# A change to a kernel

A Trainium2 kernel in raw Bass. Each change is traced through the code before it is run; then its result is given, and at the end why.

## The inputs

From the reference program:

~~~python
D_MODEL = 1024
BATCH = 1
SEQ = 128
DEPTH = 2
DEC_BATCH = 1
DEC_SEQ = 256
PAST_LEN = 128
GRID_W = 64
HEAD_DIM = 64
NA_HEADS = 4
NA_WIN_H = 8
NA_WIN_W = 16
MLA_HEADS = 6
MLA_Q_RANK = 256
MLA_KV_RANK = 128
MLA_NOPE_DIM = 64
MLA_ROPE_DIM = 32
MLA_V_DIM = 64
MLA_QK_DIM = MLA_NOPE_DIM + MLA_ROPE_DIM
SWA_HEADS = 6
SWA_KV_HEADS = 2
SWA_WINDOW = 128
ROPE_BASE = 10000.0
Q_BLOCK = 128
N_EXPERTS = 16
N_EXPERT_GROUPS = 4
EXPERTS_PER_GROUP = N_EXPERTS // N_EXPERT_GROUPS
TOP_K = 2
D_EXPERT = 512
RMS_EPS = 1e-6
N_MOD = 6
NA_IN = 3 * NA_HEADS * HEAD_DIM
MLA_IN = MLA_Q_RANK + MLA_KV_RANK + MLA_ROPE_DIM
SWA_IN = (SWA_HEADS + 2 * SWA_KV_HEADS) * HEAD_DIM
IN_WIDTH = NA_IN + MLA_IN + SWA_IN
MIX_WIDTH = NA_HEADS * HEAD_DIM + MLA_HEADS * MLA_V_DIM + SWA_HEADS * HEAD_DIM
kernel_name = "hybrid_prefix_flow_trunk_step"
~~~

## The kernel

This version passes the check below. Parts that the changes do not touch are left out, as marked.

~~~python
from contextlib import ExitStack
import numpy as np
import concourse.bass as bass
from concourse import mybir
F32 = mybir.dt.float32
F32R = mybir.dt.float32r
BF16 = mybir.dt.bfloat16
I32 = mybir.dt.int32
ALU = mybir.AluOpType
ACT = mybir.ActivationFunctionType
AX = mybir.AxisListType
P = 128
D = 1024
KT = D // P
DEPTH = 2
TP = 128
TS = 256
T = TP + TS
NT = T // P
# ... lines 20 to 24 left out
MH, QR, KR, ND, RD, VD = 6, 256, 128, 64, 32, 64
QKD = ND + RD
SH, SKV = 6, 2
SWIN = 128
NE, NG, EPG, TOPK = 16, 4, 4, 2
# ... lines 30 to 37 left out
BIG = 2048.0
# ... lines 39 to 43 left out
PASSES = NT
# ... lines 45 to 62 left out
CONST = {}
# ... lines 64 to 66 left out
    CONST[_n] = (_at, _w)
    _at += _w
CONST_W = _at
KEPT_W = CONST_W - 2 * TS
# ... lines 71 to 107 left out
    put("before", np.tile((e[None, :] < e[:, None]).astype(np.float32).reshape(1, 16), (P, 1)))
# ... lines 109 to 156 left out
    at, signalled, busy, where = 0, [0] * NB, [None] * NB, {}
# ... lines 158 to 166 left out
        before = {busy[k] for k in taken if busy[k] is not None}
# ... lines 168 to 174 left out
STEPS = [(pair, t) for pair in PAIR_ORDER for t in range(NT)]
# ... lines 176 to 180 left out
def heads(pair):
    return (("na", (2 * pair, 2 * pair + 1)) if pair < 2 else ("mla", (2 * pair - 4, 2 * pair - 3)) if pair < 5
            else ("swa", (pair - 5, pair - 2)))
# ... lines 184 to 192 left out
def build(nc, A, C_dram, O):
    with ExitStack() as ctx:
        def sb(name, shape, dt=F32):
            return ctx.enter_context(nc.sbuf_tensor(name, shape, dt))
        def both(name, shape, halves=False):
            with ExitStack() as first:
                plain = first.enter_context(nc.sbuf_tensor(name, shape, F32))
            if not halves:
                return plain, sb(name + "_r", shape, F32R)
            with ExitStack() as first:
                rounded = first.enter_context(nc.sbuf_tensor(name + "_r", shape, F32R))
            return plain, rounded, sb(name + "_h", shape[:-1] + [2 * shape[-1]], BF16)
        def sem(name):
            return ctx.enter_context(nc.semaphore(name))
        ring, ring_r = zip(*(both(f"ring{i}", [P, CW]) for i in range(SLOTS)))
        cst = sb("cst", [P, KEPT_W])
        zT = sb("zT", [P, KT, T])
        hT, hT_r, hT_h = both("hT", [P, KT, T], halves=True)
        vT = sb("vT", [P, 2, P])
        modT = sb("modT", [P, DEPTH, 48, 2])
        gain = sb("gain", [P, 2, KT, 2])
        sil = sb("sil", [P, 3, 16])
        sil32 = sb("sil32", [P, KT, 32])
        arow = sb("arow", [P, 512])
        identb, onesb, trib, iotab = (sb(name, [P, P], BF16) for name in ("identb", "onesb", "trib", "iotab"))
        swab = sb("swab", [P, 2 * TS], BF16)
        sinks = sb("sinks", [P, DEPTH, SH])
        ns = sb("ns", [P, 6, NT])
        st = sb("st", [P, 4, 6, 2])
        nsink = sb("nsink", [P, DEPTH, 3, 2])
# ... lines 223 to 228 stand in the diff
        gsl = sb("gsl", [P, NE])
        gcol = sb("gcol", [P, 2])
        wqb = sb("wqb", [P, 2, MH * QKD])
        wkvb = sb("wkvb", [P, MH * (ND + VD)])
        WORK = 16384
        work, work_r, work_h = both("work", [P, WORK], halves=True)
        at = [0]
        def carve(n, base=None, src=work):
            if base is not None:
                at[0] = base
            a = at[0]
            at[0] += n
            assert at[0] <= WORK, at[0]
            return src[:, 2 * a:2 * at[0]] if src is work_h else src[:, a:a + n]
        def c3(v, a):
            return v.rearrange("p (a b) -> p a b", a=a)
        xrows = c3(carve(NT * D, 0), NT)
        vecs = c3(carve(2 * P), 2)
        swaf = carve(2 * TS)
        qna = c3(carve(2 * T, 0), 2)
        kna = c3(carve(2 * TK), 2)
        vna = c3(carve(4 * NAH * HD), 4)
        kpeT = carve(TK)
        mq_at = at[0]
        mq = c3(carve(MH * T), MH)
        mk_at = at[0]
        mk = c3(carve(MH * TK), MH)
        mv = c3(carve(4 * MH * VD), 4)
        swq = c3(carve(3 * T), 3)
        swk = carve(TK)
        swv = c3(carve(4 * SKV * HD), 4)
        bm_at = at[0]
        bm = c3(carve(2 * NAH * TS), 2 * NAH)
        pr_at = at[0]
        o_low_at = pr_at - (KT - 1) * T
# ... lines 264 to 270 stand in the diff
        in_hi = [c3(carve(P * KT // 2, 3840 + i * P * KT // 2, src=work_r), KT // 2) for i in range(2)]
        x_high = [carve(T, src=work_r) for _ in range(2)]
        assert at[0] <= mk_at
        carve(0, mk_at + 2 * NAH * TS)
        x_high += [carve(T, src=work_r) for _ in range(KT - 2)]
# ... lines 276 to 279 left out
        sqm = c3(carve(3 * T), 3)
        out_hi = [c3(carve(P * KT // 2, i * P * KT // 2, src=work_r), KT // 2) for i in range(2)]
        o_high = [carve(T, (mq_at if i < 6 else P * KT - 6 * T) + T * i, src=work_r) for i in range(KT)]
        o_low = [carve(T, o_low_at + T * i if i < KT - 1 else 2 * D + KT * 48, src=work_r) for i in range(KT)]
        assert o_low_at + T * (KT - 1) <= pr_at
        cq = c3(carve(2 * T, pr_at), 2)
        ropet = c3(carve(2 * TS), 2)
        ckvT = carve(TK)
        bpad = carve(TW)
        swq_sw, swk_sw = hT[:, 3:6, 0:TS], arow[:, 0:TS]
        rows_o = hT[:, 6:8, :].rearrange("p a b -> p (a b)")[:, 0:4 * P + RD]
        grow = c3(carve(2 * D, 0), 2)
        xs_hi, xs_lo = (c3(carve(D, src=work_r), KT) for _ in range(2))
        ysb = c3(carve(2 * D), 2)
        sa = carve(DE)
        aT_hi, aT_lo = (c3(carve(DE, src=work_r), 4) for _ in range(2))
        yl_at = at[0]
        w_hi = c3(carve(2 * CW, src=work_r), 2)
# ... lines 298 to 300 left out
        wr32 = c3(carve(KT * 32, 2 * D), KT)
        onehot = hT_h.rearrange("p k t -> p (k t)").rearrange("p (b t e s) -> p b t e s", b=NG, t=NT, e=EPG)
        hrow = [grow[:, 0, :], grow[:, 1, :], carve(D, 2 * D)]
        rlog = carve(T)
        rw = c3(carve(12 * 48, 6 * D + DE), 12)
        cmp1 = carve(192).rearrange("p (g j i) -> p g j i", j=4, i=4)
        cmp2 = carve(192).rearrange("p (g j i) -> p g j i", j=4, i=4)
# ... lines 308 to 314 stand in the diff
        ident, ones = cv("ident"), cv("ones")
        hscr = nc.dram_tensor("hscr", [T, D], F32, kind="Internal").ap()
        yscr = nc.dram_tensor("yscr", [TOPK * T, D], F32, kind="Internal").ap()
        bscr = nc.dram_tensor("bscr", [DEPTH * NAH * DRS, GW * TW], F32, kind="Internal").ap()
        bmscr = nc.dram_tensor("bmscr", [P, DEPTH, 2 * NAH * TS], F32, kind="Internal").ap()
# ... lines 320 to 323 left out
        bX, bG, bU, bA, bY = banks[0:2], banks[2], banks[3], banks[4], banks[5:7]
        bS = (bY[1], bY[0], bA, bY[1])
# ... lines 326 to 369 left out
        s_kpr = sem("s_kpr")
# ... lines 371 to 407 left out
        s_y = sem("s_y")
        s_ys = sem("s_ys")
        s_sc = [sem(f"s_sc{i}") for i in range(2)]
        s_yl = [sem(f"s_yl{i}") for i in range(3)]
        s_ysum = sem("s_ysum")
        s_gfin = sem("s_gfin")
        s_fsq = sem("s_fsq")
        s_out = sem("s_out")
# ... lines 416 to 421 stand in the diff
        s_evac = [sem(f"s_evac{b}") for b in range(NB)]
        def wait(eng, s, v):
            if isinstance(v, int) and v <= 0:
                return
# ... lines 426 to 431 left out
        def fill_begin(j):
            for b, n in JOB[j][2]:
                nc.tensor.wait_ge(s_evac[b], n)
            return bank(j)
        def filled(j, ins):
            ins.then_inc(s_fill[JOB[j][0]], 1)
# ... lines 438 to 462 left out
        def sel(cond):
            return slice(TP, T) if cond == 0 else slice(0, TP)
        def further_passes(eng, most, run, skip, p=1):
            with eng.If(most > P * p):
                run(p)
                if p + 1 < PASSES:
                    further_passes(eng, most, run, skip, p + 1)
            with eng.Else():
                skip(p, PASSES - p)
# ... lines 472 to 474 left out
            return pos % SLOTS, pos // SLOTS
        def moe_land(l, p, slot, use):
            if p == 0:
                return s_land[slot], landed(l, MOE_AT[l] + SLOTS * use + slot)[1]
# ... lines 479 to 484 stand in the diff
                return first + (kind if e == 0 else MOE_CH - 1)
            return 3 * e - 1 + kind + first
        def gathers(l, p):
            return (s_g, [l * k for k in G_PASS]) if p == 0 else (s_gf[l, p], [0, 0])
        def scatters(l, p):
            return (s_sc, l * SC_PASS) if p == 0 else (s_scf[l, p], 0)
# ... lines 491 to 495 left out
        def ring_after_experts(sp, slot, n):
            s, back = ((s_gu, 1), (s_y, 2), (s_gd, 0), (s_gu, 0), (s_y, 1), (s_y, 0))[slot]
            sp.wait_ge(s, n * NE - back)
# ... lines 499 to 502 left out
        def _(sp):
            sp.dma_start(cst[:, 0:2 * P], C_dram[:, 0:2 * P]).then_inc(s_const, 16)
            for t in range(NT):
                src = A["x_prompt"][0] if t == 0 else A["x_sample"][0, (t - 1) * P:t * P, :]
                sp.dma_start(xrows[:, t, :], src).then_inc(s_x[t], 16)
            def chunk(l, k, parts):
                slot = k % SLOTS
                if k >= SLOTS:
                    is_filled(sp, last_reader(l, k - SLOTS))
                elif l > 0:
                    if k == 4:
                        sp.wait_ge(s_yl[NT - 1], 16 * l)
                    ring_after_experts(sp, slot, PASSES * (l - 1) + 1)
                for dst, src in parts(ring[slot][:]):
                    sp.dma_start(dst, src).then_inc(s_land[slot], 16)
# ... lines 518 to 548 left out
            for l in range(DEPTH):
                w_in = (cols(A["w_in"][l], 0, 512), cols(A["w_in"][l], 512, 512), in_tail(l), in_swq(l))
                for k, (kind, *x) in enumerate(STREAM[l]):
                    if (l, k) == (0, len(ADA_FIRST) + 1):
                        sp.dma_start(cst[:, 2 * P:], C_dram[:, 2 * P:KEPT_W]).then_inc(s_const2, 16)
                        sp.dma_start(swaf, C_dram[:, KEPT_W:CONST_W]).then_inc(s_swaf, 16)
# ... lines 555 to 560 left out
                def load(l, p, slot, use, w, e):
                    src = w[l, e] if isinstance(e, int) else w[l, bass.ds(e, 1)].rearrange("a p n -> (a p) n")
                    sp.dma_start(ring[slot][:], src).then_inc(moe_land(l, p, slot, 0)[0], 16)
                def stream(p):
                    n = PASSES * l + p
                    def before(slot):
                        if p == 0:
                            is_filled(sp, last_reader(l, MOE_AT[l] - SLOTS + slot))
                        else:
                            ring_after_experts(sp, slot, n)
                    before(0)
                    load(l, p, 0, 0, wg_d, 0)
                    before(1)
                    load(l, p, 1, 0, wu_d, 0)
                    def step(i, u):
                        e = 2 * i + 1 + u
                        for kind, (w, s, back) in enumerate(((wg_d, s_gd, 1), (wu_d, s_gu, 1), (wd_d, s_y, 2))):
                            slot, use = place(u, kind)
                            if isinstance(i, int) and i == 0 and use == 0:
                                before(slot)
                            elif isinstance(i, int) and i == 0:
                                sp.wait_ge((s_gd, s_gu)[slot], n * NE + 1)
                            else:
                                sp.wait_ge(s, e + n * NE - back)
                            load(l, p, slot, use, w, e - (kind == 2))
                    step(0, 0)
                    step(0, 1)
                    with sp.Fori(1, NE // 2 - 1) as i:
                        step(i, 0)
                        step(i, 1)
                    step(NE // 2 - 1, 0)
                    sp.wait_ge(s_gd, n * NE + NE - 1)
                    load(l, p, 5, 0, wd_d, NE - 1)
                    if p:
                        sp.wait_ge(s_y, (n + 1) * NE)
# ... lines 596 to 607 stand in the diff
                    dst = O["y_prompt"][0] if t == 0 else O["y_sample"][0, (t - 1) * P:t * P, :]
                    half = slice(512 * h, 512 * h + 512)
                    sp.dma_start(dst[:, half], xrows[:, t, half]).then_inc(s_out, 16)
            sp.wait_ge(s_out, 16 * 2 * NT)
            sp.wait_ge(s_store, 16 * 6 * DEPTH)
        @block.tensor
        def _(pe):
            mm = nc.tensor.matmul
            turn_ = nc.tensor.transpose
            def turn4(j, src):
                b = fill_begin(j)
                for k in range(4):
                    last = turn_(b[:, k * P:(k + 1) * P], src(k), ident)
                filled(j, last)
            def piece_sums(l, t, h):
                pe.wait_ge(s_sqr, PIECES * l + 2 * t + h + 1)
                last = mm(bN[:, t:t + 1], sqr[:, 2 * t + h, :], ones[:, 0:1], start=(h == 0), stop=(h == 1))
                if (t, h) == (NT - 1, 1):
                    last.then_inc(s_sum, 1)
            def busy(n):
                for _ in range(n):
                    mm(banks[6][:], onesb[:], identb[:].unsqueeze(1).to_broadcast([P, 4, P]), start=True, stop=True)
            def sums_of_added(l):
                pe.wait_ge(s_sqadd, (KT - 1) * (l + 1))
                for t in range(NT):
                    last = mm(bN[:, t:t + 1], sq_sum[:, t * P:(t + 1) * P], ones[:, 0:1], start=True, stop=True)
# ... lines 634 to 636 left out
            def sums(j, sq, nk):
                b = fill_begin(j)
                for t in range(NT):
                    for k in range(nk):
                        last = mm(b[:, t:t + 1], sq[:, k, t * P:(t + 1) * P], ones[:, 0:1], start=(k == 0), stop=(k == nk - 1))
                filled(j, last)
            def spread(j, n):
                pe.wait_ge(s_root, n)
                b = fill_begin(j)
                for t in range(NT):
                    last = mm(b[:, t * P:(t + 1) * P], ns[:, 1, t:t + 1].to_broadcast([P, P]), ident, start=True, stop=True)
                filled(j, last)
# ... lines 649 to 658 left out
            for l in range(DEPTH):
                def ada(j, l=l):
                    kind, x, c = j[0], int(j[1]), int(j[2:])
                    if kind == "A":
                        w = arrived(pe, l, ("ada", x, c)).rearrange("p (k n) -> p k n", k=KT)
                        b = fill_begin((l, j))
                        for k in range(KT):
                            last = mm(b[32 * (k % 4):32 * (k % 4) + 32, :], sil32[:, k, :], w[:, k, :], start=(k < 4), stop=(k >= 4),
                                      skip_group_check=True)
# ... lines 668 to 820 left out
                pe.wait_ge(s_kpr, l + 1)
                def scores(i):
                    pair, t = STEPS[i]
                    g, hs = heads(pair)
                    if t > 0:
                        pe.wait_ge(s_qkv, 3 * l + (pair - 1 if g == "mla" else 3))
# ... lines 827 to 840 left out
                    if t > 0 and g == "swa":
                        for s in range(2):
                            last = mm(b[:, s, 0:TS], identb[:], swab[:, (t - 1) * TS:t * TS], start=False, stop=True,
                                      skip_group_check=True)
# ... lines 845 to 853 left out
                def values(i):
                    pair, t = STEPS[i]
# ... lines 856 to 893 left out
                for k in range(KT):
                    h_ready(l, 1, k)
                    last = mm(b[32 * (k % 4):32 * (k % 4) + 32, 0:T], wr32[:, k, :], hT[:, k, :], start=(k < 4), stop=(k >= 4),
                              skip_group_check=True)
# ... lines 898 to 926 left out
                def experts(p):
                    n = PASSES * l + p
                    def by_slot(q):
                        pe.wait_ge(s_oneh, n * NG + q + 1)
                        if q == NG - 1:
                            pe.wait_ge(s_slot, n * NG + 1)
# ... lines 933 to 945 left out
                    wait(pe, s_ys, n * NE)
# ... lines 947 to 957 left out
                    def product(outs, x_hi, x_lo, slot, m, done, whole=None, middle=None):
# ... lines 959 to 974 left out
                        last.then_inc(done, 1)
# ... lines 976 to 990 left out
                    def down(e, slot):
                        pe.wait_ge(s_as, n * NE + e + 1)
                        wait(pe, s_ys, n * NE + e)
                        product(bY, aT_hi, aT_lo, slot, chunk_no(l, p, e + 1, 2), s_y)
                    def turn_a(e):
                        pe.wait_ge(s_a, n * NE + e + 1)
                        for k in range(4):
                            last = turn_(bA[:, k * P:(k + 1) * P], sa[:, k::4], ident)
# ... lines 999 to 1001 left out
                    if p == 0:
                        for _ in range(6):
                            mm(bU[:], onesb[:], swab[:], start=True, stop=True)
# ... lines 1005 to 1027 left out
                    down(NE - 1, SLOTS - 1)
                experts(0)
                most = counts[0]
                def skip_experts(p, many):
                    pe.wait_ge(s_y, NE * (PASSES * l + p))
# ... lines 1033 to 1039 stand in the diff
                for j in BETWEEN_LAST if l == 0 else []:
# ... lines 1041 to 1051 stand in the diff
                        turn4(f"fo{t}{h}", lambda k: zT[:, 4 * h + k, t * P:(t + 1) * P])
                if l == DEPTH - 1:
                    returned(0)
                    for t in range(1, NT):
                        returned(t)
                        turned_out(t - 1)
                    turned_out(NT - 1)
                    continue
# ... lines 1060 to 1074 left out
        def _(act):
            A_ = nc.scalar.activation
            def copy(j, dst, n, rows=slice(0, P), scale=1.0):
# ... lines 1078 to 1081 left out
                evac(j, A_(dst, src, ACT.Copy, scale=scale))
            row = 0
            for name, n in (("b_ada", DEPTH * 48), ("g_attn", DEPTH * KT), ("g_ffn", DEPTH * KT)):
# ... lines 1085 to 1092 left out
            def piece_squares(written):
                for t in range(NT):
                    for h in range(2):
                        read_out(act, written(t, h))
                        x = slice(4 * h, 4 * h + 4), slice(t * P, (t + 1) * P)
                        A_(hT[:, x[0], x[1]], zT[:, x[0], x[1]], ACT.Square).then_inc(s_sq, 1)
            def o_split(l):
                for k in range(KT):
                    act.wait_ge(s_o, KT * l + PAIR_ORDER.index(k) + 1)
                    A_(o_high[k], hT[:, k, :], ACT.Copy).then_inc(s_o_hi, 1)
            def out_high(l, n):
                w = arrived(act, l, ("out", n // 4)).rearrange("p (k n) -> p k n", k=KT)
                for half in range(2):
# ... lines 1106 to 1109 left out
                    A_(out_hi[half], w[:, 4 * half:4 * half + 4, (n % 4) * P:(n % 4) * P + P], ACT.Copy).then_inc(s_outw_hi, 1)
# ... lines 1111 to 1114 left out
            def squares_behind_out(l):
                o_split(l)
                out_high(l, 1)
                for n in range(KT):
# ... lines 1119 to 1123 left out
                    A_(sq_new[n % 2] if n else sq_sum, zT[:, n, :], ACT.Square).then_inc(s_sq, 1)
# ... lines 1125 to 1139 left out
            for l in range(DEPTH):
                route = ada_jobs(ADA_ROUTE[l])
                if l == 0:
                    act.wait_ge(s_silx, 1)
                    A_(sil[:, 1, :], sil[:, 0, :], ACT.Exp, scale=-1.0).then_inc(s_silx, 1)
# ... lines 1145 to 1150 left out
                for k in range(KT):
# ... lines 1152 to 1155 left out
                    A_(x_high[k], hT[:, k, :], ACT.Copy).then_inc(s_inx_hi, 1)
                def high(name):
# ... lines 1158 to 1161 left out
                    for half in range(2):
# ... lines 1163 to 1166 left out
                        A_(in_hi[half][:, :, skip:m], w[:, 4 * half:4 * half + 4, c + skip:c + m], ACT.Copy).then_inc(s_inw_hi, 1)
# ... lines 1168 to 1220 left out
                def exps(i):
                    pair, t = STEPS[i]
# ... lines 1223 to 1231 left out
                    if i == 2:
                        act.wait_ge(s_kpr, l + 1)
# ... lines 1234 to 1241 left out
                    if pair >= 5:
                        A_(st[:, r, 3, :], st[:, r, 2, :], ACT.Exp).then_inc(s_snk, 1)
# ... lines 1244 to 1271 left out
                A_(rw[:, 0, :], rw[:, 0, :], ACT.Exp, scale=-1.0).then_inc(s_rexp, 1)
# ... lines 1273 to 1279 left out
                def experts(p):
                    n = PASSES * l + p
                    def upper(e, kind, slot, i=0, use=0):
# ... lines 1283 to 1288 left out
                        A_(w_hi[:, slot % 2, :], ring[slot][:], ACT.Copy).then_inc(s_hi, 1)
                    def tokens_upper(e):
# ... lines 1291 to 1298 left out
                        A_(x[:, 4:8, :], bX[1][:].rearrange("p (k s) -> p k s", k=4), ACT.Copy).then_inc(s_xh, 1)
                    def silu(e):
                        act.wait_ge(s_gd, n * NE + e + 1)
                        wait(act, s_at, n * NE + e)
                        A_(sa, bG[:], ACT.Silu).then_inc(s_sg, 1)
                    def turned_upper(e):
                        act.wait_ge(s_at, n * NE + e + 1)
                        wait(act, s_y, n * NE + e)
                        A_(aT_hi, bA[:].rearrange("p (k s) -> p k s", k=4), ACT.Copy).then_inc(s_ah, 1)
                    def rows_out(e, par, stored):
                        act.wait_ge(s_y, n * NE + e + 1)
                        wait(act, scatters(l, p)[0][par], stored)
                        A_(ysb[:, par, 0:512], bY[0][:], ACT.Copy)
                        A_(ysb[:, par, 512:1024], bY[1][:], ACT.Copy).then_inc(s_ys, 1)
                    wait(act, s_y, n * NE)
# ... lines 1314 to 1322 left out
                    def step(i, u, last=False):
# ... lines 1324 to 1335 left out
                        rows_out(e - 1, u, scatters(l, p)[1] + 16 * i)
                        turned_upper(e)
                    step(0, 0)
                    step(0, 1)
                    with act.Fori(1, NE // 2 - 1) as i:
# ... lines 1341 to 1347 stand in the diff
                def skip_experts(p, many):
                    act.wait_ge(s_ys, NE * (PASSES * l + p))
# ... lines 1350 to 1360 stand in the diff
                for h in range(2):
                    b = take(act, f"fo{t}{h}")
                    A_(hT[:, 4 * h:4 * h + 4, t * P:(t + 1) * P], b[:].rearrange("p (k s) -> p k s", k=4), ACT.Square,
                       accum_out=fsum[:, t, h:h + 1]).then_inc(s_fsq, 1)
        @block.vector
        def _(v):
            tt, ts, stt, tc = (nc.vector.tensor_tensor, nc.vector.tensor_scalar, nc.vector.scalar_tensor_tensor,
# ... lines 1368 to 1370 left out
            tc(identb[:], ident)
# ... lines 1372 to 1375 left out
            def add_piece(l, i):
                t, h = divmod(i, 2)
                v.wait_ge(s_sq, squares_before(l, 0) + i + 1)
                nc.vector.tensor_reduce(sqr[:, i, :], hT[:, 4 * h:4 * h + 4, t * P:(t + 1) * P].rearrange("p k n -> p n k"),
                                        AX.X, ALU.add).then_inc(s_sqr, 1)
# ... lines 1381 to 1386 left out
            chain(ts(sil[:, 2, :], sil[:, 1, :], 1.0, None, ALU.add))
# ... lines 1388 to 1395 left out
            def rsqrt(j, nfeat):
# ... lines 1397 to 1401 left out
                ins = ts(ns[:, 0, :], b[:, 0:NT], 1.0 / nfeat, EPS, ALU.mult, ALU.add)
# ... lines 1403 to 1459 left out
            for l in range(DEPTH):
# ... lines 1461 to 1500 left out
                for k in range(KT):
                    v.wait_ge(s_inx_hi, KT * l + k + 1)
                    tt(hT_r[:, k, :], hT[:, k, :], x_high[k].bitcast(F32), ALU.subtract).then_inc(s_inx_lo, 1)
# ... lines 1504 to 1561 left out
                if l == 0:
                    v.wait_ge(s_bs, 16 * 4)
                    for l2 in range(DEPTH):
                        ts(nsink[:, l2].rearrange("p j s -> p s j"), sinks[:, l2].rearrange("p (s j) -> p s j", s=2), -1.0, None, ALU.mult)
                def top(i):
                    pair, t = STEPS[i]
# ... lines 1568 to 1570 left out
                    if pair < 2 and t > 0:
                        v.wait_ge(s_bm, 16 * (l + 1))
                        first = (t - 1) * NAH + 2 * pair
                        chain(tt(b[:, :, 0:TS], b[:, :, 0:TS], bm[:, first:first + 2, :], ALU.add))
                    ins = nc.vector.tensor_reduce(st[:, r, 0, :], b, AX.X, ALU.max, negate=True)
                    if pair >= 5:
                        chain(ins)
                        chain(tt(st[:, r, 0, :], st[:, r, 0, :], nsink[:, l, pair - 5, :], ALU.min))
                        ins = tt(st[:, r, 2, :], st[:, r, 0, :], nsink[:, l, pair - 5, :], ALU.subtract)
                    ins.then_inc(s_max, 1)
                def norm(i):
                    pair, t = STEPS[i]
# ... lines 1583 to 1586 left out
                    if pair >= 5:
                        v.wait_ge(s_snk, l * 9 + i - 14)
                        chain(tt(st[:, r, 5, :], den, st[:, r, 3, :], ALU.add))
                        den = st[:, r, 5, :]
                    chain(nc.vector.reciprocal(st[:, r, 4, :], den))
                    for s in range(2):
                        x = pr[(2 * i + s) % 6][:, 0:n]
# ... lines 1594 to 1599 stand in the diff
                    tc(hT[:, pair, :], bO[nth % 2][:, 0:T]).then_inc(s_o, 1)
                def o_rest(k):
                    v.wait_ge(s_o_hi, KT * l + k + 1)
                    tt(o_low[k], hT[:, k, :], o_high[k].bitcast(F32), ALU.subtract).then_inc(s_o_lo, 1)
                def out_low(n, half):
                    slot = landed(l, STREAM[l].index(("out", n // 4)))[0]
                    w, w_low = (r[slot][:].rearrange("p (k n) -> p k n", k=KT) for r in (ring, ring_r))
                    c = slice((n % 4) * P, (n % 4) * P + P)
                    v.wait_ge(s_outw_hi, 14 * l + 2 * (n - 1) + half + 1)
                    x = slice(4 * half, 4 * half + 4)
                    tt(w_low[:, x, c], w[:, x, c], out_hi[half].bitcast(F32), ALU.subtract).then_inc(s_outw_lo, 1)
                def first_expert_low(half):
                    v.wait_ge(s_hi, chunk_no(l, 0, 0, 0) + 1)
                    x = slice(CW // 2 * half, CW // 2 * half + CW // 2)
# ... lines 1614 to 1623 left out
                def add_squares(n):
# ... lines 1625 to 1627 left out
                    tt(sq_sum, sq_sum, sq_new[n % 2], ALU.add).then_inc(s_sqadd, 1)
# ... lines 1629 to 1632 left out
                for n in range(KT):
# ... lines 1634 to 1637 left out
                    for cond in range(2):
                        x = zT[:, n, sel(cond)]
                        ins = stt(x, b[:, sel(cond)], modT[:, l, 16 + n, cond:cond + 1], x, ALU.mult, ALU.add)
# ... lines 1641 to 1674 left out
                chain(ts(R[1], R[0], 1.0, None, ALU.add))
                chain(nc.vector.reciprocal(R[2], R[1]))
                chain(tt(te(R[3]), te(R[2]), brt[:].unsqueeze(1).to_broadcast([P, NT, NE]), ALU.add))
                beaten(R[3], R[5], NT * NG)
                chain(ts(R[5], R[5], TOPK - 0.5, None, ALU.is_lt))
                chain(tt(R[6], R[3], R[5], ALU.mult))
                chain(nc.vector.tensor_reduce(R[7][:, 0:NT * NG], g4(R[6]), AX.X, ALU.add))
                beaten(R[7][:, 0:NT * NG], R[8][:, 0:NT * NG], NT)
                chain(ts(R[8][:, 0:NT * NG], R[8][:, 0:NT * NG], 0.5, None, ALU.is_lt))
                tid = cv("tokid").rearrange("p (t c) -> p t c", c=2)
                tc(vals[:, :, :, 0:2], tid.unsqueeze(2).to_broadcast([P, NT, NE, 2]))
                tc(vals[:, :, :, 2], tid[:, :, 0:1].to_broadcast([P, NT, NE]))
                tt(g4(maskh), g4(R[5]), R[8][:, 0:NT * NG].unsqueeze(2).to_broadcast([P, NT * NG, EPG]), ALU.mult)\
# ... lines 1688 to 1691 left out
                chain(tt(cmp1, spread4(maskh, "i"), before.unsqueeze(1).to_broadcast([P, NT * NG, EPG, EPG]), ALU.mult))
                chain(nc.vector.tensor_reduce(g4(R[10]), cmp1, AX.X, ALU.add))
                chain(stt(vals[:, :, :, 3], te(R[10]), float(T), tid[:, :, 1:2].to_broadcast([P, NT, NE]), ALU.mult, ALU.add))
                b = take(v, (l, "rank"))
                stt(rankh, b[:, 0:NT * NE], 1.0, maskh, ALU.add, ALU.mult)
                evac((l, "rank"), stt(rank, b[:, 0:NT * NE], 1.0, maskh, ALU.add, ALU.mult))
                read_out(v, (l, "rank"))
                def weights():
                    chain(tt(R[6], R[2], maskh, ALU.mult))
                    chain(nc.vector.tensor_reduce(R[9][:, 0:NT], te(R[6]), AX.X, ALU.add))
                    chain(nc.vector.reciprocal(R[9][:, 4:4 + NT], R[9][:, 0:NT]))
                    chain(tt(te(R[6]), te(R[6]), R[9][:, 4:4 + NT].unsqueeze(2).to_broadcast([P, NT, NE]), ALU.mult))
# ... lines 1704 to 1707 left out
                def experts(p):
                    n = PASSES * l + p
                    if p:
                        ts(rank, rank, -float(P), None, ALU.add).then_inc(s_rest, 1)
                        v.wait_ge(s_rest, 2 * ((PASSES - 1) * l + p) - 1)
                        tc(rankh, rank).then_inc(s_rest, 1)
                        v.wait_ge(s_rest, 2 * ((PASSES - 1) * l + p))
# ... lines 1715 to 1721 stand in the diff
                        pairs = bS[q][:, 0:4 * EPG].rearrange("p (e c b) -> p e c b", e=EPG, c=2)
                        nc.vector.tensor_reduce(slotf[:, q], pairs, AX.X, ALU.add).then_inc(s_slotf, 1)
                        v.wait_ge(s_slotf, NG * n + q + 1)
                        ts(idx[:, EPG * q:EPG * (q + 1), :], slotf[:, q], BIG, None, ALU.add).then_inc(s_slot, 1)
                    def gate_weights():
                        v.wait_ge(s_slotw, n + 1)
                        nc.vector.tensor_reduce(gsl[:], banks[7][:, 0:3 * NE].rearrange("p (e c) -> p e c", c=3), AX.X, ALU.add)\
                            .then_inc(s_gsl, 1)
                    def onehots(q):
                        for t in range(NT):
                            ins = tt(onehot[:, q, t], iotab[:].unsqueeze(1).to_broadcast([P, EPG, P]),
                                     rk[:, t, q * EPG:(q + 1) * EPG].unsqueeze(2).to_broadcast([P, EPG, P]), ALU.is_equal)
# ... lines 1734 to 1778 left out
                    if p == 0:
                        weights()
                    tokens_rest(1)
                    slots(1)
# ... lines 1783 to 1788 stand in the diff
                    turned_rest(0)
                    rest(1, 1, place(0, 1)[0])
                    def step(i, u, last=False):
                        e = 2 * i + 1 + u
# ... lines 1793 to 1808 left out
                experts(0)
                v.wait_ge(s_cnt, l + 1)
                most = v.value_load(cnti[0:1, 0:1], min_val=0, max_val=T)
                def skip_experts(p, many):
                    v.wait_ge(s_lo, MOE_CH * (PASSES * l + p))
                    v.wait_ge(s_as, NE * (PASSES * l + p))
                    for s, k in ((s_rest, 2), (s_oneh, NG), (s_slotf, NG), (s_slot, NG), (s_gsl, 1), (s_gcol, NE), (s_xlow, 1), (s_xs, NE), (s_lo, MOE_CH),
                                 (s_a, NE), (s_as, NE)):
                        v.sem_inc(s, many * k)
# ... lines 1818 to 1831 stand in the diff
                        b = take(v, (l, f"y{t}{h}"))
                        for k in range(4):
                            x = zT[:, 4 * h + k, t * P:(t + 1) * P]
                            ins = stt(x, b[:, k * P:(k + 1) * P], modT[:, l, 40 + 4 * h + k, cond:cond + 1], x, ALU.mult, ALU.add)
                        evac((l, f"y{t}{h}"), ins)
                        if 2 * t + h and l + 1 < DEPTH:
                            add_piece(l + 1, 2 * t + h - 1)
                if l + 1 < DEPTH:
# ... lines 1840 to 1842 left out
            chain(nc.vector.tensor_reduce(ns[:, 4, :], fsum, AX.X, ALU.add))
            chain(ts(ns[:, 0, :], ns[:, 4, :], 1.0 / D, EPS, ALU.mult, ALU.add))
            chain(newton())
            v.wait_ge(s_gfin, 16)
            for t in range(NT):
                for h in range(2):
                    half = slice(512 * h, 512 * h + 512)
                    evac(f"fo{t}{h}", stt(xrows[:, t, half], bank(f"fo{t}{h}")[:], ns[:, 1, t:t + 1], gfin[:, half], ALU.mult, ALU.mult))
        @block.gpsimd
        def _(g):
            bound_h, bound_y = g.to_reg(T - 1), g.to_reg(TOPK * T - 1)
            chain = Chain(g, s_chainp)
            chain(nc.gpsimd.memset(bpad, 0.0))
            def masked_bias(l):
# ... lines 1857 to 1866 left out
                for i in range(8):
                    piece = b3[:, n * i:n * i + n, :]
                    ins = nc.gpsimd.tensor_tensor(piece, piece, cv("colmask").unsqueeze(1).to_broadcast([P, n, GW]), ALU.add)
# ... lines 1870 to 1873 left out
            for l in range(DEPTH):
# ... lines 1875 to 1883 left out
                g.dma_start(wqb[:], A["w_mla_qb"][l].rearrange("(k p) n -> p k n", p=P)).then_inc(s_lat, 16)
                g.dma_start(wkvb[:], A["w_mla_kvb"][l]).then_inc(s_lat, 16)
                if l == 0:
                    for l2 in range(DEPTH):
                        g.dma_start(sinks[:, l2, :], A["swa_sink"][l2:l2 + 1, :].to_broadcast([P, SH])).then_inc(s_bs, 16)
                    g.dma_start(brt[:], A["b_router"].rearrange("(o e) -> o e", o=1).to_broadcast([P, NE])).then_inc(s_bs, 16)
                    g.dma_start(wr[:], A["w_router"].rearrange("(k p) e -> p k e", p=P)).then_inc(s_bs, 16)
                    for i in range(DEPTH * NAH):
                        g.dma_start(bpad[DRS * i:DRS * (i + 1), GW - NWW:GW + NWW - 1],
                                    A["na_rpb"][i // NAH, i % NAH, NWH - GR:NWH + GR - 1, :]).then_inc(s_bp, 16)
                    g.wait_ge(s_bp, 16 * DEPTH * NAH)
                    nrow = DEPTH * NAH * DRS
                    g.dma_start(bscr.rearrange("r (q c) -> r q c", q=GW), bpad[0:nrow, :].unsqueeze(1).to_broadcast([nrow, GW, TW]))\
                        .then_inc(s_bscr, 16)
                    g.wait_ge(s_bscr, 16)
                    g.wait_ge(s_swab, 1)
                    masked_bias(0)
                read_out(g, (l, "cache2"))
                g.dma_start(bm.rearrange("p h n -> p (h n)"), bmscr[:, l, :]).then_inc(s_bm, 16)
# ... lines 1903 to 1908 stand in the diff
                                  ("new_na_v", vna[:, 0, :]), ("new_swa_v", swv[:, 0, :])):
                    dst = O[name][0, l]
                    if len(dst.shape) == 3:
                        dst = dst.rearrange("t h d -> t (h d)")
# ... lines 1913 to 1917 left out
                if l + 1 < DEPTH:
                    masked_bias(l + 1)
                else:
                    g.dma_start(gfin, A["g_final"].rearrange("(o d) -> o d", o=1).to_broadcast([P, D])).then_inc(s_gfin, 16)
                g.wait_ge(s_hscr, 16 * NT * (l + 1))
                def experts(p):
                    n = PASSES * l + p
                    for e in range(-2, NE + 2):
                        if e + 2 < NE:
                            g.wait_ge(s_slot, NG * n + min((e + 2) // EPG, NG - 1) + 1)
                            wait(g, s_xt, n * NE + max(e + 1, 0))
                            g.indirect_dma_start(grow[:, e % 2, :], None, hscr,
                                                 bass.IndirectOffsetOnAxis(ap=idx[:, e + 2, 0:1], axis=0),
# ... lines 1931 to 1936 stand in the diff
                experts(0)
                g.wait_ge(s_cnt, l + 1)
                most = g.value_load(cnti[0:1, 0:1], min_val=0, max_val=T)
                def experts_and_scatters(p):
                    experts(p)
                    for k in range(2):
                        g.wait_ge(gathers(l, p)[0][k], G_PASS[k])
                        g.wait_ge(scatters(l, p)[0][k], SC_PASS)
                    g.sem_inc(s_further, 1)
                further_passes(g, most, experts_and_scatters, lambda p, many: g.sem_inc(s_further, many))
# ... lines 1947 to 1949 left out
OUTS = [("y_prompt", (1, TP, D)), ("y_sample", (1, TS, D)), ("new_na_k", (1, DEPTH, TP, NAH, HD)),
        ("new_na_v", (1, DEPTH, TP, NAH, HD)), ("new_mla_ckv", (1, DEPTH, TP, KR)), ("new_mla_kpe", (1, DEPTH, TP, RD)),
        ("new_swa_k", (1, DEPTH, TP, SKV, HD)), ("new_swa_v", (1, DEPTH, TP, SKV, HD))]
# ... lines 1953 to 1969 left out
~~~

## The check

Each version is built for the chip and then run in the instruction-level simulator with its race detector on. The run must end, and the outputs must be finite and agree with the reference within bounds. A version can fail by a data race, a semaphore race, a deadlock, NaN or inf, wrong values, a read of memory that it has not written, or a refusal by the build. The simulator fills memory that was never written with NaN and refuses most reads of bytes that still belong to an earlier tile. The race detector takes semaphore waits and drains, with what follows from them, as order. Queue order serves between TensorE's matmuls and transposes, except in the row-tile case below; on another engine it does not order a compute instruction's write after an earlier compute instruction's read, whatever the distance. It also counts as data races, when nothing orders them, two engines on one PSUM bank and 32-partition quadrant, reads included; two matmuls from different row tiles of one tiling mode into one bank and quadrant; and two Pool instructions in which different Q7 cores both read or both write the same 16 partitions, the cores being counted from each operand's start partition. A wait on an engine's compute instruction covers its earlier compute instructions. Most reads of SBUF or PSUM bytes last written under another tensor's name are refused, padding included.

## Change 1, to the kernel above

~~~diff
--- before.py
+++ after.py
@@ -223,6 +223,7 @@
         wr = sb("wr", [P, KT, NE])
         brt = sb("brt", [P, NE])
         cnt = sb("cnt", [P, 4])
+        slot_last = sb("slot_last", [P, NT])
         cnti = sb("cnti", [P, 2], I32)
         idx = sb("idx", [P, NE, 2], I32)
         slotf = sb("slotf", [P, NG, EPG, 2])
@@ -264,7 +265,9 @@
         pr5 = c3(carve(5 * T), 5)
         pr = [pr5[:, 0], pr5[:, 1], pr5[:, 2], pr5[:, 3], pr5[:, 4], kpeT[:, 0:T]]
         sq_sum, sq_new = pr5[:, 0], [pr5[:, 1], pr5[:, 2]]
-        gfin = wqb[:].rearrange("p k n -> p (k n)")[:, 0:D]
+        gfin = cst[:, CONST["cos"][0]:CONST["cos"][0] + D]
+        y_last = wqb[:].rearrange("p k n -> p (k n)")[:, 0:D]
+        onehot_last = wkvb[:, 0:T]
         fsum = st[:, 0, 0:NT, :]
         pt = [c3(wqb[:].rearrange("p k n -> p (k n)")[:, 0:2 * T], 2), c3(wkvb[:, 0:2 * T], 2)]
         bm_made = c3(carve(2 * NAH * TS, mk_at), 2 * NAH)
@@ -308,7 +311,7 @@
         assert at[0] <= yl_at
         xs1_hi, xs1_lo = (c3(carve(D, 4 * D + D * i, src=work_r), KT) for i in range(2))
         sqr = c3(carve(PIECES * P, 4 * D), PIECES)
-        yl = carve(2 * NT * D, yl_at).rearrange("p (t k d) -> p t k d", t=NT, k=2)
+        yl = [c3(carve(2 * D, 0 if t == NT - 1 else yl_at + 2 * D * t), 2) for t in range(NT)]
         def cv(name):
             a, w = CONST[name]
             return cst[:, a:a + w]
@@ -416,6 +419,10 @@
         s_gf = {(l, p): [sem(f"s_g_{l}{p}{i}") for i in range(2)] for l in range(DEPTH) for p in range(1, PASSES)}
         s_scf = {(l, p): [sem(f"s_sc_{l}{p}{i}") for i in range(2)] for l in range(DEPTH) for p in range(1, PASSES)}
         s_further = sem("s_further")
+        s_zero = sem("s_zero")
+        s_cleared = sem("s_cleared")
+        s_slot_last = sem("s_slot_last")
+        s_onehot_last = sem("s_onehot_last")
         s_land = [sem(f"s_land{i}") for i in range(SLOTS)]
         s_land2 = [sem(f"s_landf{i}") for i in range(SLOTS)]
         s_fill = [sem(f"s_fill{b}") for b in range(NB)]
@@ -479,6 +486,8 @@
             return s_land2[slot], 16 * ((MOE_CH // SLOTS) * ((PASSES - 1) * l + p - 1) + use + 1)
         G_PASS = (16 * (NE // 2), 16 * (NE // 2))
         SC_PASS = 16 * (NE // 2)
+        def stored_in_first(l):
+            return SC_PASS, SC_PASS - (16 if l == DEPTH - 1 else 0)
         def chunk_no(l, p, e, kind):
             first = MOE_CH * (PASSES * l + p)
             if isinstance(e, int) and e in (0, NE):
@@ -596,12 +605,28 @@
                 stream(0)
                 sp.wait_ge(s_cnt, l + 1)
                 most = sp.value_load(cnti[0:1, 0:1], min_val=0, max_val=T)
+                def rows_back(passes):
+                    if passes == 1:
+                        sp.wait_ge(s_y, NE * PASSES * l + NE - 1)
+                    else:
+                        sp.wait_ge(s_y, NE * PASSES * (l + 1))
+                        sp.wait_ge(s_further, (PASSES - 1) * (l + 1))
+                    for k in range(2):
+                        sp.wait_ge(s_sc[k], l * SC_PASS + stored_in_first(l)[k])
+                    for t in range(NT):
+                        sp.dma_start(yl[t], yscr.rearrange("(k t p) d -> t p k d", k=TOPK, p=P)[t]).then_inc(s_yl[t], 16)
                 def skip_streams(p, many):
+                    if l == DEPTH - 1:
+                        rows_back(p)
                     for s in s_land2:
                         wait(sp, s, 16 * (MOE_CH // SLOTS) * ((PASSES - 1) * l + p - 1))
                         for _ in range(many):
                             sp.sem_inc(s, 16 * MOE_CH // SLOTS)
-                further_passes(sp, most, stream, skip_streams)
+                def stream_and_rows(p):
+                    stream(p)
+                    if (l, p) == (DEPTH - 1, PASSES - 1):
+                        rows_back(PASSES)
+                further_passes(sp, most, stream_and_rows, skip_streams)
             for t in range(NT):
                 for h in range(2):
                     read_out(sp, f"fo{t}{h}")
@@ -1033,7 +1058,10 @@
                     for s, k in ((s_slotp, NG), (s_slotw, 1), (s_xt, NE), (s_hu, MOE_CH), (s_gd, NE), (s_gu, NE), (s_at, NE),
                                  (s_y, NE)):
                         pe.sem_inc(s, many * k)
-                further_passes(pe, most, experts, skip_experts)
+                def experts_and_rows(p):
+                    experts(p)
+                    pe.wait_ge(s_ys, NE * (PASSES * l + p + 1))
+                further_passes(pe, most, experts_and_rows, skip_experts)
                 done = PASSES * (l + 1)
                 pe.wait_ge(s_xs, done * NE)
                 pe.wait_ge(s_as, done * NE)
@@ -1041,11 +1069,26 @@
                     if JOB[1, j][0] == 5:
                         pe.wait_ge(s_ys, done * NE)
                     ada(j, 1)
-                pe.wait_ge(s_ys, done * NE)
+                if l + 1 < DEPTH:
+                    pe.wait_ge(s_ys, done * NE)
+                else:
+                    pe.wait_ge(s_ys, NE * (PASSES * l + 1))
+                    pe.wait_ge(s_onehot_last, 1)
+                def turn4_and_last(j, t, h):
+                    b = fill_begin(j)
+                    for k in range(4):
+                        d = slice((4 * h + k) * P, (4 * h + k + 1) * P)
+                        turn_(b[:, k * P:(k + 1) * P], yl[t][:, 0, d], ident)
+                        last = mm(b[:, k * P:(k + 1) * P], y_last[:, d], onehot_last[:, t * P:(t + 1) * P], start=False, stop=True,
+                                  skip_group_check=True)
+                    filled(j, last)
                 def returned(t):
                     pe.wait_ge(s_ysum, l * NT + t + 1)
                     for h in range(2):
-                        turn4((l, f"y{t}{h}"), lambda k: yl[:, t, 0, (4 * h + k) * P:(4 * h + k + 1) * P])
+                        if l == DEPTH - 1:
+                            turn4_and_last((l, f"y{t}{h}"), t, h)
+                            continue
+                        turn4((l, f"y{t}{h}"), lambda k: yl[t][:, 0, (4 * h + k) * P:(4 * h + k + 1) * P])
                 def turned_out(t):
                     for h in range(2):
                         read_out(pe, (l, f"y{t}{h}"))
@@ -1341,7 +1384,12 @@
                         step(i, 0)
                         step(i, 1)
                     step(NE // 2 - 1, 0, last=True)
-                    rows_out(NE - 1, 1, scatters(l, p)[1] + SC_PASS - 16)
+                    if (l, p) == (DEPTH - 1, 0):
+                        act.wait_ge(s_y, n * NE + NE)
+                        A_(y_last[:, 0:512], bY[0][:], ACT.Copy)
+                        A_(y_last[:, 512:1024], bY[1][:], ACT.Copy).then_inc(s_ys, 1)
+                    else:
+                        rows_out(NE - 1, 1, scatters(l, p)[1] + SC_PASS - 16)
                 experts(0)
                 act.wait_ge(s_cnt, l + 1)
                 most = act.value_load(cnti[0:1, 0:1], min_val=0, max_val=T)
@@ -1350,11 +1398,12 @@
                     for s, k in ((s_xhigh, 1), (s_xh, NE), (s_hi, MOE_CH), (s_sg, NE), (s_ah, NE), (s_ys, NE)):
                         act.sem_inc(s, many * k)
                 further_passes(act, most, experts, skip_experts)
-                act.wait_ge(s_sc[0], (l + 1) * SC_PASS)
-                act.wait_ge(s_sc[1], (l + 1) * SC_PASS)
-                act.wait_ge(s_further, (PASSES - 1) * (l + 1))
-                for t in range(NT):
-                    act.dma_start(yl[:, t], yscr.rearrange("(k t p) d -> t p k d", k=TOPK, p=P)[t]).then_inc(s_yl[t], 16)
+                if l + 1 < DEPTH:
+                    act.wait_ge(s_sc[0], (l + 1) * SC_PASS)
+                    act.wait_ge(s_sc[1], (l + 1) * SC_PASS)
+                    act.wait_ge(s_further, (PASSES - 1) * (l + 1))
+                    for t in range(NT):
+                        act.dma_start(yl[t], yscr.rearrange("(k t p) d -> t p k d", k=TOPK, p=P)[t]).then_inc(s_yl[t], 16)
                 for j in BETWEEN_LAST + BETWEEN_ROWS if l == 0 else []:
                     ada_row(1, j)
             for t in range(NT):
@@ -1594,6 +1643,8 @@
                         ts(x, x, st[:, r, 4, s:s + 1], None, ALU.mult).then_inc(s_nrm, 1)
                 def out(nth):
                     pair = PAIR_ORDER[nth]
+                    if l == DEPTH - 1 and pair < 2:
+                        v.wait_ge(s_cleared, 16)
                     if pair == 6:
                         v.wait_ge(s_store, 16 * 6 * (l + 1))
                     v.wait_ge(s_pv, l * NS + 3 * (nth + 1))
@@ -1715,7 +1766,7 @@
                         v.wait_ge(s_y, n * NE)
                         for k in range(2):
                             v.wait_ge(gathers(l, p - 1)[0][k], gathers(l, p - 1)[1][k] + G_PASS[k])
-                            v.wait_ge(scatters(l, p - 1)[0][k], scatters(l, p - 1)[1] + SC_PASS)
+                            v.wait_ge(scatters(l, p - 1)[0][k], l * SC_PASS + stored_in_first(l)[k] if p == 1 else SC_PASS)
                     rk = te(rankh)
                     def slots(q):
                         v.wait_ge(s_slotp, NG * n + q + 1)
@@ -1783,6 +1834,14 @@
                     slots(2)
                     rest(1, 0, place(0, 0)[0])
                     slots(3)
+                    if (l, p) == (DEPTH - 1, 0):
+                        for t in range(NT):
+                            ins = ts(slot_last[:, t:t + 1], slotf[:, NG - 1, EPG - 1, 0:1], BIG + 1 - P * t, None, ALU.add)
+                        ins.then_inc(s_slot_last, 1)
+                        v.wait_ge(s_slot_last, 1)
+                        for t in range(NT):
+                            ins = ts(onehot_last[:, t * P:(t + 1) * P], cv("iota"), slot_last[:, t:t + 1], None, ALU.is_equal)
+                        ins.then_inc(s_onehot_last, 1)
                     gate_weights()
                     v.wait_ge(s_gsl, n + 1)
                     activate(0, 0)
@@ -1818,14 +1877,18 @@
                 further_passes(v, most, experts, skip_experts)
                 def add_rows(t):
                     v.wait_ge(s_yl[t], 16 * (l + 1))
-                    tt(yl[:, t, 0, :], yl[:, t, 0, :], yl[:, t, 1, :], ALU.add).then_inc(s_ysum, 1)
+                    tt(yl[t][:, 0, :], yl[t][:, 0, :], yl[t][:, 1, :], ALU.add).then_inc(s_ysum, 1)
                 for j in BETWEEN_LAST if l == 0 else []:
                     ada(1, j)
                 add_rows(0)
+                if l == DEPTH - 1:
+                    add_rows(1)
                 for t in range(NT):
                     cond = 1 if t == 0 else 0
                     for h in range(2):
-                        if h and t + 1 < NT:
+                        if l == DEPTH - 1 and (t, h) == (0, 1):
+                            add_rows(2)
+                        if h and t + 1 < NT and l + 1 < DEPTH:
                             add_rows(t + 1)
                             for j in BETWEEN_ROWS if (l, t) == (0, 0) else []:
                                 ada(1, j)
@@ -1903,6 +1966,15 @@
                 g.wait_ge(s_kr, l + 1)
                 is_filled(g, (l, "swq2"))
                 nc.gpsimd.tensor_copy(mk[ND:QKD, :, :], kpeT[ND:QKD, :].unsqueeze(1).to_broadcast([RD, MH, TK])).then_inc(s_kpr, 1)
+                if l == DEPTH - 1:
+                    zeros = hT[:, 0:2, :].rearrange("p a b -> p (a b)")[:, 0:512]
+                    g.wait_ge(s_kpr, l + 1)
+                    nc.gpsimd.memset(zeros, 0.0).then_inc(s_zero, 1)
+                    for t in range(NT):
+                        g.wait_ge(s_yl[t], 16 * l)
+                    g.wait_ge(s_zero, 1)
+                    g.dma_start(yscr.rearrange("(p r) (u d) -> p (r u) d", p=P, u=2),
+                                zeros.unsqueeze(1).to_broadcast([P, 2 * TOPK * T // P, 512])).then_inc(s_cleared, 16)
                 read_out(g, (l, "rows2"))
                 for name, src in (("new_na_k", rows_o[:, 0:2 * P]), ("new_mla_ckv", rows_o[:, 2 * P:3 * P]),
                                   ("new_swa_k", rows_o[:, 3 * P:4 * P]), ("new_mla_kpe", rows_o[:, 4 * P:4 * P + RD]),
@@ -1931,6 +2003,10 @@
                                                  bounds_check=bound_h, oob_is_err=False).then_inc(gathers(l, p)[0][e % 2], 16)
                         if e < 2:
                             continue
+                        if (l, p, e) == (DEPTH - 1, 0, NE + 1):
+                            continue
+                        if (l, p, e) == (DEPTH - 1, 0, 2):
+                            g.wait_ge(s_cleared, 16)
                         g.wait_ge(s_ys, n * NE + e - 1)
                         g.indirect_dma_start(yscr, bass.IndirectOffsetOnAxis(ap=idx[:, e - 2, 1:2], axis=0), ysb[:, e % 2, :], None,
                                              bounds_check=bound_y, oob_is_err=False).then_inc(scatters(l, p)[0][e % 2], 16)
~~~

### Trace

1. Hunks in order.
- `slot_last` [P, 3] F32, a new SBUF tensor.
- `gfin` moves from `wqb` to `cst` at "cos", 1024 columns. `y_last` takes `wqb` 0:1024 and `onehot_last` takes `wkvb` 0:384.
- `yl` becomes three views of `work`: t=0 at `yl_at`, t=1 at `yl_at+2D`, t=2 at 0.
- Four semaphores are added.
- `stored_in_first` gives the scatter counts.
- SP: `rows_back` inside the pass branches, layer 1 only.
- PE: an `s_ys` wait after each further pass, and `turn4_and_last` in layer 1.
- ACT: expert 15 of layer 1, pass 0, is copied to `y_last`. The row loads stay on ACT in layer 0 only.
- DVE: an `s_cleared` wait for pairs 0 and 1, scatter counts, `slot_last`/`onehot_last`, and the order of `add_rows`.
- Pool: zeroes `yscr` from `hT`, drops one scatter, and waits for the clear before the first scatter.

2. Sizes. `wqb` has 2·6·96 = 1152 columns, so 1024 fit. `wkvb` has 6·128 = 768, so 384 fit. `slot_last` costs 12 bytes per partition. The contents of `cst` for 1024 columns after "cos" are set by lines left out. If "iota", "tokid" or "before" lay there, layer 1 routing would break; the printed lines do not decide that.

3. Addresses in `work`, in floats: `grow` 0–2048, `xs` 2048–4096, `ysb` 4096–6144, `sa` 6144–6656, `aT` 6656–7680, `yl_at` = 7680. With CW = 4096, `w_hi[0]` is 7680–11776 and `w_hi[1]` is 11776–15872. `yl[0]` and `yl[1]` fill exactly 7680–11776. `yl[2]` fills `grow`.

4. Does `rows_back(1)` overwrite `w_hi[0]` or `grow` too early? It waits `s_y >= NE*PASSES*l + NE-1` = 48+15 = 63, which is down(14). The chunk numbering `3 * e - 1 + kind` puts gate(15) and up(15) before down(14). The last step has u=0: slots 2, 3, 4, so down(14) uses `w_hi[0]`. The remaining chunk is `down(NE - 1, SLOTS - 1)`, slot 5, so `w_hi[1]`, which `yl` does not touch. Expert 15's tokens were transposed out of `grow` before its gate product. The wait closes both; PE instructions complete in issue order, as the Trainium skill's TensorE page states for matmuls.

5. Further passes. With one pass, SP runs `skip(1, 2)` and so `rows_back(1)`. With two, `skip(2, 1)` gives `rows_back(2)`, waiting `s_y >= 96` and `s_further >= 4`. PE's skip adds the missing `s_y`, and Pool adds `s_further`. With three, `stream_and_rows` calls `rows_back(3)`. Each path loads once, and every `s_yl[t]` reaches 32.

6. Scatter counts. Loop index e=17 is expert 15 and uses semaphore 1. Semaphore 0 reaches 128+128 = 256 and semaphore 1 reaches 128+112 = 240. `stored_in_first(1)` is (128, 112), added to `l * SC_PASS`. DVE at p=1 uses the same numbers, and at p=2 `s_scf` needs 128. All are final totals of their streams, so no partial DMA count satisfies them.

7. Is the dropped row needed? Top two come from one group, and "before" counts chosen experts of lower index. Expert 15 is highest in its group, so its row is always k=1, at T+token. That row is left unwritten for tokens in pass 0. The clear covers it: "(p r) (u d)" gives 128 × 12 × 512, and the source is 512 zeros broadcast 12 times (2·2·384/128 = 12). Pass 1 rows of expert 15 still go by scatter.

8. Ordering of the clear. The old readers of `yscr` are closed by `g.wait_ge(s_yl[t], 16 * l)`, and the new writers by `g.wait_ge(s_cleared, 16)` at e=2. SP reads after `s_sc`, behind those scatters. The memset is behind `s_kpr`, which removes a Pool core overlap with the 32-partition copy, and the DMA is behind `s_zero`.

9. Is `hT[:, 0:2]` free at the memset? `is_filled(g, (l, "swq2"))` already lets Pool overwrite `mk`, where six `x_high` pieces lie, so that job must end the reads of `x_high`. The low halves are operands of the same projections. `swq_sw` is `hT[:, 3:6]` and `rows_o` is `hT[:, 6:8]`; both are disjoint from the zeros. The next printed writes are `out` for pairs 0 and 1, held by `s_cleared`. The clear depends on nothing DVE does after that wait, so there is no cycle. Projection lines left out are not seen.

10. `onehot_last`. `slotf + BIG` is the token index, as `idx` is formed. `iotab` is compared with rank+1, so iota counts from 1. `BIG + 1 - P * t` then matches token − 128t + 1. For token 130 this gives 131 (no match), 3 and −125, so it is correct. An empty slot gives 2049, 1921, 1793: no match. The `s_slotf` wait in `slots(3)` covers the read of `slotf`, and `s_slot_last` covers both the RAW on `slot_last` and the later rewrite of `slotf`.

11. `y_last` could bring NaN through 0·NaN in empty slots. An out-of-bounds gather leaves old `grow` rows. `grow[:, 0]` and `grow[:, 1]` held `hrow`, then tokens of earlier experts, so they are finite. ACT writes all 1024 columns of all 128 partitions before `s_ys` reaches 64.

12. PSUM accumulation. Each k transposes into its 128 columns, then a matmul with `start=False` adds to them. The next transpose may clear the bank's bits, but column block k is finished and its data stay. The Trainium skill's PSUM page says an fp32 transpose sets the bits of its outputs, so the matmul accumulates. Shapes: `y_last[:, d].T @ onehot_last` is [d, token], like the transpose. All operands are F32 and no row tiles are involved.

13. PSUM banks after the shortened wait. `s_ys >= NE*(PASSES*l+1)` = 64 means bY has been read by ACT in pass 0. A further pass waits its own `s_ys` in `experts_and_rows`. ACT produces that without PE's later work, so nothing deadlocks. Skips add counts.

14. Reuse of `wqb` and `wkvb`. Their attention readers, `pt` uses among them, are on PE. DVE and ACT reach this point only after routing, which follows the out projection, so those reads are covered. `gfin`'s target was read by rope. Its DMA comes after the point where the other branch runs `masked_bias(l + 1)`, whose `bm_made` lies over `mk`; so the scores must be over, and rope precedes them. The exact wait is in left-out lines.

15. Tail. DVE runs add_rows(0), add_rows(1), y00, add_rows(2), y01. PE runs returned(0), returned(1), turned_out(0), returned(2). No wait looks forward. `xrows` overlaps `yl[2]`, but those writes follow `fsum`, which needs every `s_fsq` and so the transposes of t=2. In layer 0, ACT's load into `grow` follows all `s_sc` and `s_further`.

16. Weighing. No fault is found in printed lines. The riskiest new access is the early load of `yl` over `w_hi[0]` and `grow`, closed by the `s_y` wait of 63 and the slot parity. Remaining risk lies in the hidden layout after "cos" and the hidden waits around `gfin` and `hT`. The forecast is that it passes.

Verdict before the run: it passes the check (chance of passing: 77 in 100).

### Result

The version passed the check. It also gave the right result on a Trainium2 chip.

## Why change 1 passed

A near version failed with a data race:

~~~text
RaceCondition: Serialization hazard (Pool instruction with Q7 core 0 writing SBUF partitions 64-79 then Pool instruction with Q7 core 4 writing SBUF partitions 64-79): the earlier instruction is Pool instruction #131 and engine Pool is only synchronized with Pool instructions through #121 when the current instruction issues; two Q7 cores both reading, or both writing, the same 16 SBUF partitions at the same time can corrupt data and hang the Pool engine (seen on trn2 hardware). Make the Pool engine wait for the earlier instruction's completion before it issues the current one.
Earlier instruction:
[cut]
~~~

From that version to this one:

~~~diff
--- before.py
+++ after.py
@@ -1969,4 +1969,5 @@
                 if l == DEPTH - 1:
                     zeros = hT[:, 0:2, :].rearrange("p a b -> p (a b)")[:, 0:512]
+                    g.wait_ge(s_kpr, l + 1)
                     nc.gpsimd.memset(zeros, 0.0).then_inc(s_zero, 1)
                     for t in range(NT):
~~~

The easiest place to break is the new Pool `memset` right behind the copy into `mk[ND:QKD, :, :]`. That copy starts at partition 64, so Q7 core 0 writes partitions 64-79. The memset writes `hT`, which starts at partition 0, so core 4 writes 64-79.

Issue order does not separate the cores. The GPSIMD page states that consecutive Pool instructions are no barrier between Q7 cores, and the message adds that two cores writing the same 16 partitions can corrupt data and hang the engine on trn2.

`g.wait_ge(s_kpr, l + 1)` keeps it right. The copy carries `.then_inc(s_kpr, 1)`, one per layer, so in layer 1 the wait for 2 is met only when that layer's copy has completed.

The near version lacks exactly this line. Its message names core 0, then core 4, on partitions 64-79, with instruction #131 beyond the last synchronized one, #121. The operands fit the copy and the memset, though the message as printed names neither.

In the kernel before the change no memset stood right behind the copy.

The later DMA from `zeros` is held by `g.wait_ge(s_zero, 1)`, and the first scatter by `g.wait_ge(s_cleared, 16)`.

The trace in hindsight. The forecast was right. Step 8 decided it: the memset behind `s_kpr` "removes a Pool core overlap with the 32-partition copy", which is the near version's fault. Step 16 ranked the early load of `yl` as riskier; its wait recounts to 48 + 15 = 63. One detail of step 9 does not hold, as the next paragraph shows; the other steps are not shown to be false.

Step 9 puts six `x_high` pieces in `mk`. They run from 2048 to 2048 + 6·384 = 4352 columns past `mk_at`, while `mk` has 6·`TK` columns. `TK` is not printed, but `PAST_LEN` plus `T` is 512, which also fits the four blocks of `mv`. That gives `mk` 3072 columns, so only two pieces and part of a third lie in it. The argument from Pool's overwrite of `mk` is therefore weaker than stated. Step 2 (layout after "cos") and step 14 (the wait before the `gfin` load) also rested on left-out lines. The pass settles those doubts for the simulated input, and the chip gave the right result. Which pass counts that input takes is not printed, so the further-pass branches of steps 5 and 13 may be not run.

To carry over. When a Pool compute instruction is added next to another whose operand starts at a different partition, count the Q7 cores from each start. If different cores write the same 16 partitions, look for a wait on the earlier one's completion semaphore.
